# A change to a kernel

A Trainium2 kernel in raw Bass. Each change is traced through the code before it is run; then its result is given, and at the end why.

## The inputs

From the reference program:

~~~python
D_MODEL = 1024
BATCH = 1
SEQ = 512
DEPTH = 1
MEM_LEN = 256
H_MEM = 4
MEM_HD = 128
MEM_WIDTH = H_MEM * MEM_HD
Q_BLOCK = 128
H_MLA = 8
MLA_NOPE = 64
MLA_ROPE = 32
MLA_V = 64
Q_LORA = 384
KV_LORA = 256
ROPE_THETA = 10000.0
MLA_WIDTH = H_MLA * MLA_V
H_FOX = 8
FOX_HD = 64
FOX_WIDTH = H_FOX * FOX_HD
MIX_WIDTH = MLA_WIDTH + FOX_WIDTH
IN_SIZES = (Q_LORA, KV_LORA, MLA_ROPE, FOX_WIDTH, FOX_WIDTH, FOX_WIDTH, H_FOX)
IN_COLS = Q_LORA + KV_LORA + MLA_ROPE + 3 * FOX_WIDTH + H_FOX
D_FF = -(-(8 * D_MODEL) // (3 * 256)) * 256
EPS = 1e-6
kernel_name = "hymba_style_mla_fox_hybrid"
_drawn_inputs = setup_inputs
def setup_inputs(seed: int = 0) -> dict:
    key = jax.random.key(seed)
    ks = jax.random.split(key, 24)
    def dense(k, shape, fan_in):
        return jax.random.normal(k, shape, jnp.float32) * (fan_in ** -0.5)
    def gain(k, shape):
        return 1.0 + 0.02 * jax.random.normal(k, shape, jnp.float32)
    return {
        "x": jax.random.normal(ks[0], (BATCH, SEQ, D_MODEL), jnp.float32),
        "mem": jax.random.normal(ks[1], (BATCH, MEM_LEN, D_MODEL), jnp.float32),
        "mix_norm_g": gain(ks[2], (DEPTH, D_MODEL)),
        "w_in": dense(ks[3], (DEPTH, D_MODEL, IN_COLS), D_MODEL),
        "cq_norm_g": gain(ks[4], (DEPTH, Q_LORA)),
        "ckv_norm_g": gain(ks[5], (DEPTH, KV_LORA)),
        "w_uq": dense(ks[6], (DEPTH, Q_LORA, H_MLA * (MLA_NOPE + MLA_ROPE)), Q_LORA),
        "w_ukv": dense(ks[7], (DEPTH, KV_LORA, H_MLA * (MLA_NOPE + MLA_V)), KV_LORA),
        "forget_bias": jax.random.uniform(ks[8], (DEPTH, H_FOX), jnp.float32, 2.0, 6.0),
        "mla_out_g": gain(ks[9], (DEPTH, MLA_WIDTH)),
        "fox_out_g": gain(ks[10], (DEPTH, FOX_WIDTH)),
        "w_out": dense(ks[11], (DEPTH, MIX_WIDTH, D_MODEL), MIX_WIDTH),
        "mem_q_norm_g": gain(ks[12], (DEPTH, D_MODEL)),
        "mem_kv_norm_g": gain(ks[13], (DEPTH, D_MODEL)),
        "w_mq": dense(ks[14], (DEPTH, D_MODEL, MEM_WIDTH), D_MODEL),
        "w_mkv": dense(ks[15], (DEPTH, D_MODEL, 2 * MEM_WIDTH), D_MODEL),
        "w_mo": dense(ks[16], (DEPTH, MEM_WIDTH, D_MODEL), MEM_WIDTH),
        "ffn_norm_g": gain(ks[17], (DEPTH, D_MODEL)),
        "w_gate": dense(ks[18], (DEPTH, D_MODEL, D_FF), D_MODEL),
        "w_up": dense(ks[19], (DEPTH, D_MODEL, D_FF), D_MODEL),
        "w_down": dense(ks[20], (DEPTH, D_FF, D_MODEL), D_FF),
        "final_norm_g": gain(ks[21], (D_MODEL,)),
    }
def setup_inputs(seed=0):
    import zlib
    import numpy as np
    out = dict(_drawn_inputs(seed))
    spreads = {}
    factors = {'cq_norm_g': 5.555,
     'ckv_norm_g': 3.524,
     'mla_out_g': 5.284,
     'fox_out_g': 5.096,
     'mem_q_norm_g': 8.0,
     'mem_kv_norm_g': 8.0,
     'ffn_norm_g': 5.162,
     'final_norm_g': 2.74}
    for name, (base, spread) in spreads.items():
        noise = np.random.default_rng([zlib.crc32(name.encode()), seed]).standard_normal(out[name].shape)
        drawn = base * np.exp(spread * noise) if base else spread * noise
        out[name] = __import__('jax').numpy.asarray(drawn.astype(out[name].dtype))
    for name, factor in factors.items():
        out[name] = (out[name] * factor).astype(out[name].dtype)
    return out
~~~

## The kernel

This version passes the check below. Parts that the changes do not touch are left out, as marked.

~~~python
from contextlib import ExitStack
import numpy as np
import concourse.bass as bass
from concourse import mybir
F32 = mybir.dt.float32
F32R = mybir.dt.float32r
BF16 = mybir.dt.bfloat16
ALU = mybir.AluOpType
ACT = mybir.ActivationFunctionType
AX = mybir.AxisListType
P = 128
D = 1024
SEQ = 512
MEM = 256
NT = SEQ // P
NM = MEM // P
KD = D // P
NH = 8
HD = 64
ROPE = 32
QK = HD + ROPE
Q_LORA = 384
KV_LORA = 256
CQ, CKV = Q_LORA // P, KV_LORA // P
H_MEM = 4
MEM_HD = 128
D_FF = 2816
NF = D_FF // P
HALF = 512
EPS = 1e-6
SLOT = 1024
TILE_ORDER = (3, 2, 0, 1)
RAW = 3
SPLIT = 2
MLA_SCALE = float(QK) ** -0.5
FOX_SCALE = float(HD) ** -0.5
MEM_SCALE = float(MEM_HD) ** -0.5
MASKED = 1e30
P_OFF = [0, 128, 384, 768]
P_COLS = 1280
NC_LAT = CQ + CKV
RF = ROPE + NH
MEMT_SLOT = (0, 6)
MEM_SQUARE_SLOT = 3
SLOTS = 3
def fitted(fam):
    plan = {}
    names, first = [("cT", c) for c in range(NC_LAT - 1)], 0
    if fam == 1:
        names, first = [("mk", h) for h in range(H_MEM)], 8 * SLOTS - 4 * H_MEM
        for m in range(NM):
            for half in range(2):
                plan[MEMT_SLOT[m] + half] = (("memT", m, half), 3)
    room, n = 8 * SLOTS - first, 4 * len(names)
    plan.update({first + q * room // n: (names[q // 4], q % 4) for q in range(n)})
    return plan
C_CQ, C_CKV, C_ROPE, C_QF, C_KF, C_VF, C_F = 0, 384, 640, 672, 1184, 1696, 2208
MEM_STEPS = ([("mq", 0), ("mq", 1), ("MS", 0), ("mq", 2), ("MPT", 0), ("MS", 1), ("mq", 3), ("MPV", 0), ("MPT", 1),
              ("MS", 2), ("MPV", 1), ("mo", 0, 0, 0), ("mo", 0, 0, 1), ("MPT", 2), ("MS", 3), ("MPV", 2),
              ("mo", 0, 0, 2), ("mo", 0, 0, 3), ("MPT", 3), ("MPV", 3)]
             + [("mo", 0, 2, t) for t in range(NT)] + [("mo", 1, k, t) for t in range(NT) for k in (0, 2)])
OUT_BANKS = [(4, 5, 7, 0), (1, 2, 3, 6)] * 2
class Banks:
    def __init__(self):
        self.turns = [0] * 8
        self.hi_turns = [0] * 8
        self.use = {}
    def add(self, key, bank, split=False):
        self.turns[bank] += 1
        if split:
            self.hi_turns[bank] += 1
        self.use[key] = (bank, self.turns[bank], self.hi_turns[bank])
def plan_banks():
    bk = Banks()
    for t in range(NT):
        for half in range(2):
            bk.add(("xT", t, half), 2 * t + half, True)
    for t in range(NT):
        bk.add(("vf", t), t, True)
    bk.add(("rf",), 4)
    for t in range(NT):
        bk.add(("qf", t), 4 + t)
    bk.add(("rft",), 0)
    bk.add(("cum",), 0)
    for t in range(NT):
        bk.add(("kf", t), t)
    s_turn = [0]
    def attention(heads):
        first, last = heads[0], heads[-1]
        plan = fitted(first // NH)
        def scores(g, i):
            bk.add(("S", g, i), s_turn[0] % 2)
            if i == 2:
                bk.use[("S", g, 0)] = bk.use[("S", g, 2)]
            s_turn[0] += 1
        def transposed(g, part):
            bk.add(("PT", g, part), (2, 3, 6)[part], True)
        def qkt(g):
            bk.add(("QT", g), 4, True)
            bk.add(("KT", g), 5, True)
        def fit(g, slot):
            name, quarter = plan.get((g - first) * SLOTS + slot, (None, 0))
            if name and (quarter == 0 or name[0] == "memT"):
                bk.add(name, 7, True)
        qkt(first)
        for g in heads:
            scores(g, 3)
            scores(g, 2)
            fit(g, 0)
            if g < last:
                qkt(g + 1)
            if g > first + 1:
                bk.add(("PV", g - 2), 6, True)
            if g > first:
                transposed(g - 1, 0)
            scores(g, 1)
            fit(g, 1)
            if g > first:
                transposed(g - 1, 1)
                transposed(g - 1, 2)
            fit(g, 2)
        bk.add(("PV", last - 1), 6, True)
        if first == 0:
            bk.add(("cT", NC_LAT - 1), 7, True)
        else:
            for t in range(NT):
                bk.add(("out", 0, t), OUT_BANKS[0][t])
        for part in range(3):
            transposed(last, part)
        bk.add(("PV", last), 6, True)
    attention(list(range(NH)))
    bk.add(("cssq",), 7)
    for t in range(NT):
        for n in range(2):
            bk.add(("uq", t, n), 2 * t + n)
    for t in range(NT):
        for n in range(2):
            bk.add(("ukv", t, n), 2 * t + n, True)
    bk.add(("ssq", 0), 6)
    attention(list(range(NH, 2 * NH)))
    for stage in range(1, 4):
        if stage == 2:
            bk.add(("ssq", 1), 4)
        for t in range(NT):
            bk.add(("out", stage, t), OUT_BANKS[stage][t])
    for m in range(NM):
        bk.add(("mv", m), m, True)
    for t in range(NT):
        for half in range(2):
            bk.add(("h1T", t, half), (2 * t + half + 2) % 8, True)
    for step in MEM_STEPS:
        if step[0] == "mq":
            bk.add(step, 4 + step[1], True)
        elif step[0] == "MS":
            for u in range(2):
                bk.add(("MS", step[1], u), u)
        elif step[0] == "MPT":
            for j in range(NM):
                bk.add(("MPT", step[1], j), 2 + j, True)
        elif step[0] == "MPV":
            bk.add(step, 2, True)
        elif step[0] == "mo" and step[2] == 0:
            bk.add(("mo", step[1], step[3]), 4 * (1 - step[1]) + step[3])
    for t in range(NT):
        for half in range(2):
            bk.add(("h2T", t, half), (2 * t + half) % 8, True)
    for f in range(NF):
        bk.add(("gate", f), 2 * (f % 4))
        bk.add(("up", f), 2 * (f % 4) + 1)
    for t in range(NT):
        for n in range(2):
            bk.add(("down", t, n), 2 * t + n)
    return bk.use
def build(nc, a, out):
    use = plan_banks()
    with ExitStack() as ctx:
        def sb(name, shape, dt=F32):
            return ctx.enter_context(nc.sbuf_tensor(name, shape, dt))
        def sem(name):
            return ctx.enter_context(nc.semaphore(name))
        w_raw = sb("w_raw", [P, RAW, SLOT])
        w_hi = sb("w_hi", [P, SPLIT, SLOT], F32R)
        w_lo = sb("w_lo", [P, SPLIT, SLOT], F32R)
        xt_hi = sb("xt_hi", [P, KD, SEQ], F32R)
        xt_lo = sb("xt_lo", [P, KD, SEQ], F32R)
        resid = sb("resid", [P, NT, D])
        work = sb("work", [P, 2, D])
        nat = sb("nat", [P, 2 * NT * NH * QK])
        arena = sb("arena", [P, NF * 2 * HALF], F32R)
        ident = sb("ident", [P, P])
        ident_bf = sb("ident_bf", [P, P], BF16)
        mask_bf = sb("mask_bf", [P, P], BF16)
        upto = sb("upto", [P, P])
        ones = sb("ones", [P, P])
        rope_tab = sb("rope_tab", [P, 2, NT, ROPE])
        rope_a = sb("rope_a", [P, NT, ROPE])
        rope_b = sb("rope_b", [P, NT, ROPE])
        krf = sb("krf", [P, NT, ROPE + NH])
        kro = sb("kro", [P, NT, ROPE])
        fbias = sb("fbias", [P, NH])
        fz = sb("fz", [P, NT, NH])
        fa = sb("fa", [P, NT, NH])
        fe = sb("fe", [P, NT, NH])
        fl = sb("fl", [P, NT, NH])
        logf = sb("logf", [P, NT, NH])
        g_out = sb("g_out", [P, NH])
        g_lat = sb("g_lat", [P, NC_LAT])
        q_scale = sb("q_scale", [P, NT])
        NNORM = 4 + 4 + 4 + 8 + 2 + 4 + 4 + 4
        ssq = sb("ssq", [P, NNORM])
        msq = sb("msq", [P, NNORM])
        rstd = sb("rstd", [P, NNORM])
        neg_half = sb("neg_half", [P, 4])
        neg_max = sb("neg_max", [P, 2 * NH, NT])
        row_sum = sb("row_sum", [P, 2 * NH, NT])
        row_inv = sb("row_inv", [P, 2 * NH, NT])
        resid_flat = resid[:, :, :].rearrange("p t n -> p (t n)")
        work_flat = work[:, :, :].rearrange("p t n -> p (t n)")
        nat_q = nat[:, 0:NT * NH * QK].rearrange("p (t h c) -> p t h c", t=NT, h=NH)
        nat_k = nat[:, NT * NH * QK:].rearrange("p (t h c) -> p t h c", t=NT, h=NH)
        g_mix = nat[:, 0:D]
        x_rows = [work[:, 0, :], work[:, 1, :], nat[:, D:2 * D], nat[:, 2 * D:3 * D]]
        lat_acc = resid_flat[:, 2560:3584].rearrange("p (f n) -> p f n", f=2)
        lat_tmp = resid_flat[:, 3584:4096]
        mem_row = resid_flat[:, 2560:3584]
        q_cos, q_sin = (resid_flat[:, i * NT * NH * ROPE:(i + 1) * NT * NH * ROPE].rearrange(
            "p (t h c) -> p t h c", t=NT, h=NH) for i in range(2))
        rf_t = resid_flat[0:RF, 0:SEQ]
        sq_acc = work_flat[:, 0:HALF]
        g_memkv = [resid_flat[:, 3584:4096], work_flat[:, HALF:2 * HALF]]
        sq_tmp = work_flat[:, 2 * HALF:4 * HALF].rearrange("p (f n) -> p f n", f=2)
        h_rows = [work[:, 0, :], work[:, 1, :], nat[:, 0:D], nat[:, D:2 * D]]
        g_memq, g_ffn, g_final = (nat[:, 2048 + i * D:3072 + i * D] for i in range(3))
        silu_buf = nat[:, 0:2 * HALF].rearrange("p (s n) -> p s n", s=2)
        h_buf = nat[:, 2 * HALF:4 * HALF].rearrange("p (s n) -> p s n", s=2)
        def region(start, *dims):
            n = int(np.prod(dims))
            ap = arena[:, start:start + n]
            if len(dims) == 2:
                ap = ap.rearrange("p (a b) -> p a b", a=dims[0])
            return ap
        qt_hi, qt_lo, kt_hi, kt_lo = (region(i * 1024, 2, HALF) for i in range(4))
        pt_hi, pt_lo = region(4096, 2, P_COLS), region(6656, 2, P_COLS)
        ct_hi, ct_lo = region(9216, NC_LAT, HALF), region(11776, NC_LAT, HALF)
        vm_hi, vm_lo = xt_hi[:, 0:4, :], xt_lo[:, 0:4, :]
        vf_hi, vf_lo = region(14336, NT, HALF), region(16384, NT, HALF)
        of_hi, of_lo = region(18432, NT, HALF), region(20480, NT, HALF)
        om_hi, om_lo = vf_hi, vf_lo
        mt_hi, mt_lo = (x[:, 4:8, :].rearrange("p a (b n) -> p (a b) n", b=2) for x in (xt_hi, xt_lo))
        mem_junk = [region(start, 1, D)[:, 0, :] for start in (6656, 12288)]
        mk_hi, mk_lo = region(9216, H_MEM, MEM), region(10240, H_MEM, MEM)
        mv_hi, mv_lo = region(11264, NM, HALF), region(12288, NM, HALF)
        mq_hi, mq_lo = region(0, H_MEM, HALF), region(2048, H_MEM, HALF)
        mp_hi, mp_lo = region(18432, 4, HALF), region(20480, 4, HALF)
        mo_hi, mo_lo = region(14336, H_MEM, HALF), region(16384, H_MEM, HALF)
        ht_hi, ht_lo = region(0, NF, HALF), region(NF * HALF, NF, HALF)
        bank = [ctx.enter_context(nc.psum_tensor(f"bank{i}", [P, HALF], F32)) for i in range(8)]
        bank_full = [sem(f"bank_full{i}") for i in range(8)]
        bank_hi = [sem(f"bank_hi{i}") for i in range(8)]
        bank_free = [sem(f"bank_free{i}") for i in range(8)]
        x_loaded = [sem(f"x_loaded{t}") for t in range(NT)]
        x_again = sem("x_again")
        consts_loaded = sem("consts_loaded")
        g_mix_loaded = sem("g_mix_loaded")
        mem_loaded = [sem(f"mem_loaded{m}") for m in range(NM)]
        late_loaded = sem("late_loaded")
        w_loaded = [sem(f"w_loaded{i}") for i in range(RAW)]
        w_hi_done = sem("w_hi_done")
        w_lo_done = sem("w_lo_done")
        w_used = sem("w_used")
        consts_made = sem("consts_made")
        nat_cleared = sem("nat_cleared")
        ssq_ready = sem("ssq_ready")
        rstd_ready = sem("rstd_ready")
        xn_ready = sem("xn_ready")
        forget_z = sem("forget_z")
        forget_l = sem("forget_l")
        logf_ready = sem("logf_ready")
        krope_nat = sem("krope_nat")
        max_ready = sem("max_ready")
        exp_done = sem("exp_done")
        inv_ready = sem("inv_ready")
        probs_ready = sem("probs_ready")
        sq_ready = sem("sq_ready")
        sq_added = sem("sq_added")
        lat_sq_ready = sem("lat_sq_ready")
        lat_sq_added = sem("lat_sq_added")
        q_scale_ready = sem("q_scale_ready")
        qrope_nat = sem("qrope_nat")
        resid_done = sem("resid_done")
        silu_done = sem("silu_done")
        h_done = sem("h_done")
        h_hi_done = sem("h_hi_done")
        h_lo_done = sem("h_lo_done")
        stored = sem("stored")
        act_chain = sem("act_chain")
        dve_chain = sem("dve_chain")
        pool_chain = sem("pool_chain")
        def rows(w):
            return w.rearrange("(k p) n -> p k n", p=P)
        slabs = []
        def slab(key, *pieces):
            slabs.append((key, pieces))
# ... lines 304 to 337 left out
        NS = len(slabs)
# ... lines 339 to 368 left out
        def slab_cols(n):
            return slabs[n][1][0][0] * slabs[n][1][0][1]
        def split_of(key, k, c0, c1):
            n = number[key]
            width = slabs[n][1][0][1]
            s = slice(k * width + c0, k * width + c1)
            return w_hi[:, n % SPLIT, s], w_lo[:, n % SPLIT, s]
        N_X, N_CQ, N_CKV, N_OUT, N_MEM, N_H1, N_H2, N_H3 = 0, 4, 8, 12, 20, 22, 26, 30
        def ssq_step(col):
            return col + 1 if col < N_CQ else col - 15
        def norm_step(col):
            if col < N_CQ:
                return col + 1
            steps = {N_CQ: 5, N_CKV: 6, N_MEM: 7, N_OUT: 8, N_MEM + 1: 9, N_OUT + 4: 10}
            return steps[col] if col in steps else col - 11
        XN_X, XN_MEM, XN_H1, XN_H2, XN_H3 = 0, 4, 8, 12, 16
        def score_col(i):
            return 3 * P if i == 0 else 0
        def squares_added(g):
            return 3 * (g // NH) + (g % NH) // 2
        block = ctx.enter_context(nc.Block())
        @block.sync
        def _(sp):
            def load_slab(n):
                key, pieces = slabs[n]
                slot = n % RAW
                if n >= RAW:
                    sp.wait_ge(w_lo_done, n - RAW + 1)
                for kk, width, c0, c1, src in pieces:
                    dst = w_raw[:, slot, 0:kk * width].rearrange("p (k n) -> p k n", k=kk)[:, :, c0:c1]
                    if isinstance(src, tuple):
                        dst = dst[:, 4 * src[0]:4 * src[0] + 4, :]
                        src = src[1]
                    sp.dma_start(dst, src).then_inc(w_loaded[slot], 16)
# ... lines 403 to 410 left out
            sp.dma_start(g_out[:, 0:4], a["fox_out_g"][0].rearrange("(c p) -> p c", p=P),
                         allow_slow_non_contiguous=True).then_inc(consts_loaded, 16)
            sp.dma_start(g_out[:, 4:8], a["mla_out_g"][0].rearrange("(c p) -> p c", p=P),
                         allow_slow_non_contiguous=True).then_inc(consts_loaded, 16)
            for g, name, n in ((g_lat[:, 0:CQ], "cq_norm_g", CQ), (g_lat[:, CQ:], "ckv_norm_g", CKV)):
                sp.dma_start(g, a[name][0].rearrange("(c p) -> p c", p=P),
                             allow_slow_non_contiguous=True).then_inc(consts_loaded, 16)
            def load_mem(m):
                sp.dma_start(mem_row, a["mem"][0, m * P:(m + 1) * P, :]).then_inc(mem_loaded[m], 16)
# ... lines 420 to 439 left out
            sp.dma_start(g_final, a["final_norm_g"].partition_broadcast(P)).then_inc(late_loaded, 16)
            b, n_turn, _ = use[("PT", 2 * NH - 1, 2)]
            sp.wait_ge(bank_full[b], n_turn)
            sp.dma_start(resid[:, :, :], a["x"][0].rearrange("(t p) n -> p t n", p=P)).then_inc(x_again, 16)
# ... lines 444 to 465 left out
            def link(ins):
                chain[0] += 1
                ins.then_inc(pool_chain, 1)
                pool.wait_ge(pool_chain, chain[0])
            def make_rstd(col, width, dim):
                if N_CQ <= col < N_MEM:
                    b, n, _ = use[("cssq",) if col < N_OUT else ("ssq", (col - N_OUT) // 4)]
                    pool.wait_ge(bank_free[b], n)
                else:
                    pool.wait_ge(ssq_ready, ssq_step(col))
                c = slice(col, col + width)
                link(pool.tensor_scalar(msq[:, c], ssq[:, c], 1.0 / dim, EPS, ALU.mult, ALU.add))
                pool.tensor_tensor(rstd[:, c], msq[:, c], neg_half[:, 0:width], ALU.pow).then_inc(rstd_ready, 1)
# ... lines 479 to 487 left out
            def normalise(g, i):
                pool.wait_ge(inv_ready, 3 * g + {3: 1, 2: 2, 0: 2, 1: 3}[i])
                s = (g % 2) * P_COLS + P_OFF[i]
                p = resid_flat[:, s:s + P * (i + 1)]
                pool.tensor_scalar(p, p, row_inv[:, g, i:i + 1], None, ALU.mult).then_inc(probs_ready, 1)
            def add_squares(g):
                pair = (g % NH) // 2
                if g % 2 == 0 or pair == 0:
                    return
                pool.wait_ge(sq_ready, g + 1)
                n = squares_added(g)
                if n > 1:
                    pool.wait_ge(sq_added, n - 1)
                pool.tensor_tensor(sq_acc, sq_acc, sq_tmp[:, pair % 2, :], ALU.add).then_inc(sq_added, 1)
            def add_latent_squares(c):
                if c in (0, CQ):
                    return
                pool.wait_ge(lat_sq_ready, c + 1)
                if c > 1:
                    pool.wait_ge(lat_sq_added, 1)
                if c > CQ:
                    pool.wait_ge(lat_sq_added, 2)
                acc = lat_acc[:, 0 if c < CQ else 1, :]
                pool.tensor_tensor(acc, acc, lat_tmp, ALU.add).then_inc(lat_sq_added, 1)
# ... lines 512 to 540 left out
        def _(act):
            chain = [0]
            def full(key):
                b, n, _ = use[key]
                act.wait_ge(bank_full[b], n)
                return b
            def take_hi(key, dst, rows_=slice(0, P), cols=slice(0, HALF), scale=1.0, view=None):
                b = full(key)
                src = bank[b][rows_, cols]
                if view:
                    src = view(src)
                act.activation(dst, src, ACT.Copy, scale=scale).then_inc(bank_hi[b], 1)
            def summed(key):
                b, n, _ = use[key]
                act.wait_ge(bank_free[b], n)
            def split_slab(n):
                if n >= NS:
                    return
                cols = slab_cols(n)
                act.wait_ge(w_loaded[n % RAW], loads_upto[n])
                if n >= SPLIT:
                    act.wait_ge(*released[n - SPLIT])
                act.activation(w_hi[:, n % SPLIT, 0:cols], w_raw[:, n % RAW, 0:cols], ACT.Copy).then_inc(w_hi_done, 1)
            def square_rows(src, junk, col):
                act.activation(junk, src, ACT.Square, accum_out=ssq[:, col:col + 1]).then_inc(ssq_ready, 1)
            def take_transposed_half(name, t, half, hi):
                take_hi((name, t, half), hi[:, 4 * half:4 * half + 4, t * P:(t + 1) * P],
                        view=lambda s: s.rearrange("p (c n) -> p c n", c=4))
            def take_transposed(name, t, hi):
                for half in range(2):
                    take_transposed_half(name, t, half, hi)
            def eat(key):
                if number[key] >= 1:
                    split_slab(number[key] + 1)
# ... lines 575 to 612 left out
            def exp_scores(g, i):
                b, n, _ = use[("S", g, i)]
                act.wait_ge(max_ready, 4 * g + {3: 1, 2: 3, 0: 3, 1: 4}[i])
                s = (g % 2) * P_COLS + P_OFF[i]
                w, c = P * (i + 1), score_col(i)
                ins = act.activation(resid_flat[:, s:s + w], bank[b][:, c:c + w], ACT.Exp, scale=-1.0,
                                     bias=neg_max[:, g, i:i + 1], accum_out=row_sum[:, g, i:i + 1])
                if i != 2:
                    ins.then_inc(bank_free[b], 1)
            def pt_hi_half(g, part):
                lo, hi = ((0, 512), (512, 1024), (1024, 1280))[part]
                take_hi(("PT", g, part), pt_hi[:, g % 2, lo:hi], cols=slice(0, hi - lo))
            def attention(first, last, o_hi):
                def qk_hi(g):
                    take_hi(("QT", g), qt_hi[0:QK, g % 2, :], rows_=slice(0, QK))
                    take_hi(("KT", g), kt_hi[0:QK, g % 2, :], rows_=slice(0, QK))
# ... lines 629 to 642 left out
                def fit(g, slot):
                    n = (g - first) * SLOTS + slot
                    name, quarter = plan.get(n, (None, 0))
                    if name and name[0] == "memT":
                        take_transposed_half(*name, mt_hi)
                    elif name:
                        fit_product(name, quarter)
                    if first and n == MEM_SQUARE_SLOT:
                        act.wait_ge(mem_loaded[1], 16)
                        square_rows(mem_row, mem_junk[1], N_MEM + 1)
# ... lines 653 to 691 left out
                else:
                    for k in (4, 6):
                        eat(("out", 0, k))
                for part in range(3):
                    pt_hi_half(last, part)
                head_out(last)
            def take_ssq(fam):
                b = full(("ssq", fam))
                act.activation(ssq[:, N_OUT + 4 * fam:N_OUT + 4 * fam + 4], bank[b][:, 0:4],
                               ACT.Copy).then_inc(bank_free[b], 1)
# ... lines 702 to 775 left out
            def act_ffn(f):
                b, n, _ = use[("gate", f)]
                act.wait_ge(bank_full[b], n)
                if f >= 2:
                    act.wait_ge(h_done, f - 1)
                act.activation(silu_buf[:, f % 2, :], bank[b][:, :], ACT.Silu).then_inc(silu_done, 1)
                act.wait_ge(h_done, f + 1)
                act.activation(ht_hi[:, f, :], h_buf[:, f % 2, :], ACT.Copy).then_inc(h_hi_done, 1)
# ... lines 784 to 796 left out
        def _(dve):
            chain = [0]
            def link(ins):
                chain[0] += 1
                ins.then_inc(dve_chain, 1)
                dve.wait_ge(dve_chain, chain[0])
            def take_lo(key, dst, hi, rows_=slice(0, P), cols=slice(0, HALF), scale=None, view=None):
                b, n, m = use[key]
                dve.wait_ge(bank_hi[b], m)
                src = bank[b][rows_, cols]
                if view:
                    src = view(src)
                if scale is None:
                    dve.tensor_tensor(dst, src, hi.bitcast(F32), ALU.subtract).then_inc(bank_free[b], 1)
                else:
                    dve.scalar_tensor_tensor(dst, src, scale, hi.bitcast(F32), ALU.mult,
                                             ALU.subtract).then_inc(bank_free[b], 1)
            def split_slab(n):
                if n >= NS:
                    return
                cols = slab_cols(n)
                dve.wait_ge(w_hi_done, n + 1)
                dve.tensor_tensor(w_lo[:, n % SPLIT, 0:cols], w_raw[:, n % RAW, 0:cols],
                                  w_hi[:, n % SPLIT, 0:cols].bitcast(F32), ALU.subtract).then_inc(w_lo_done, 1)
            def eat(key):
                if number[key] >= 1:
                    split_slab(number[key] + 1)
            def norm_rows(dst, src, col, gain):
                dve.wait_ge(rstd_ready, norm_step(col))
                return dve.scalar_tensor_tensor(dst, src, rstd[:, col:col + 1], gain, ALU.mult, ALU.mult)
            def take_transposed_half(name, t, half, hi, lo):
                s = (slice(None), slice(4 * half, 4 * half + 4), slice(t * P, (t + 1) * P))
                take_lo((name, t, half), lo[s], hi[s], view=lambda x: x.rearrange("p (c n) -> p c n", c=4))
            def take_transposed(name, t, hi, lo):
                for half in range(2):
                    take_transposed_half(name, t, half, hi, lo)
# ... lines 833 to 876 left out
            def negated_max(g, i):
                b, n, _ = use[("S", g, i)]
                dve.wait_ge(bank_full[b], n)
                c = score_col(i)
                dve.tensor_reduce(neg_max[:, g, i:i + 1], bank[b][:, c:c + P * (i + 1)], AX.X,
                                  ALU.min).then_inc(max_ready, 1)
            def invert(g, i):
                b, n, _ = use[("S", g, i)]
                dve.wait_ge(bank_free[b], n)
                c = slice(0, 3, 2) if i == 2 else slice(i, i + 1)
                dve.reciprocal(row_inv[:, g, c], row_sum[:, g, c]).then_inc(inv_ready, 1)
            def pt_lo_half(g, part):
                lo, hi = ((0, 512), (512, 1024), (1024, 1280))[part]
                take_lo(("PT", g, part), pt_lo[:, g % 2, lo:hi], pt_hi[:, g % 2, lo:hi], cols=slice(0, hi - lo))
            def attention(first, last, o_hi, o_lo):
                def qk_lo(g):
                    r = slice(0, QK)
                    take_lo(("QT", g), qt_lo[r, g % 2, :], qt_hi[r, g % 2, :], rows_=r)
                    take_lo(("KT", g), kt_lo[r, g % 2, :], kt_hi[r, g % 2, :], rows_=r)
                def head_out(g):
                    r = slice(HD * (g % 2), HD * (g % 2) + HD)
                    c = (g % NH) // 2
                    take_lo(("PV", g), o_lo[r, c, :], o_hi[r, c, :], rows_=r, scale=g_out[r, g // 2:g // 2 + 1])
                plan = fitted(first // NH)
                def fit(g, slot):
                    n = (g - first) * SLOTS + slot
                    name, quarter = plan.get(n, (None, 0))
                    if name and name[0] == "memT":
                        take_transposed_half(*name, mt_hi, mt_lo)
                    elif name:
                        fit_product(name, quarter)
                    if first and n == MEM_SQUARE_SLOT + 1:
                        norm_memory(1)
                def fit_product(name, quarter):
                    if quarter == 3:
                        c = name[1]
                        if name[0] == "mk":
                            take_lo(name, mk_lo[:, c, :], mk_hi[:, c, :], cols=slice(0, MEM))
                        else:
                            take_lo(name, ct_lo[:, c, :], ct_hi[:, c, :], scale=g_lat[:, c:c + 1])
# ... lines 917 to 946 left out
                else:
                    for k in (4, 6):
                        eat(("out", 0, k))
                for part in range(3):
                    pt_lo_half(last, part)
                head_out(last)
            def norm_memory(m):
                for h in range(2):
                    s = slice(h * HALF, (h + 1) * HALF)
                    norm_rows(mem_row[:, s], mem_row[:, s], N_MEM + m, g_memkv[h]).then_inc(xn_ready, 1)
# ... lines 957 to 1050 left out
            def dve_ffn(f):
                b, n, _ = use[("up", f)]
                bg = use[("gate", f)][0]
                dve.wait_ge(bank_full[b], n)
                dve.wait_ge(silu_done, f + 1)
                if f >= 2:
                    dve.wait_ge(h_lo_done, f - 1)
                    dve.wait_ge(h_hi_done, f - 1)
                dve.tensor_tensor(h_buf[:, f % 2, :], bank[b][:, :], silu_buf[:, f % 2, :], ALU.mult).then_inc(h_done, 1)
                dve.wait_ge(h_hi_done, f + 1)
                dve.tensor_tensor(ht_lo[:, f, :], h_buf[:, f % 2, :], ht_hi[:, f, :].bitcast(F32),
                                  ALU.subtract).then_inc(h_lo_done, 1)
# ... lines 1063 to 1086 left out
        def _(pe):
            def claim(key):
                b, n, _ = use[key]
                if n > 1:
                    pe.wait_ge(bank_free[b], n - 1)
                return b
            def ready(key):
                b, n, _ = use[key]
                pe.wait_ge(bank_free[b], n)
            def product(dst, a_hi, a_lo, b_hi, b_lo, first, last):
                pe.matmul(dst, a_hi, b_hi, start=first, stop=False, skip_group_check=True)
                pe.matmul(dst, a_hi, b_lo, start=False, stop=False, skip_group_check=True)
                return pe.matmul(dst, a_lo, b_hi, start=False, stop=last, skip_group_check=True)
            def slab_ready(key):
                pe.wait_ge(w_lo_done, number[key] + 1)
            def transpose_half(name, t, half, src):
                b = claim((name, t, half))
                for c in range(4):
                    mm = pe.transpose(bank[b][:, c * P:(c + 1) * P],
                                      src[:, (4 * half + c) * P:(4 * half + c + 1) * P], ident[:, :])
                mm.then_inc(bank_full[b], 1)
            def transpose_rows(name, t, src):
                for half in range(2):
                    transpose_half(name, t, half, src)
# ... lines 1111 to 1134 left out
            def in_projection(name, tile_ready=None, after_first=None):
                tokens_times_weights([(name, k) for k in range(0, KD, 2)], lambda t, n: (name, t), xt_hi, xt_lo,
                                     HALF, list(range(KD)), tile_ready=tile_ready, after_first=after_first)
            def transposed_ready(name, t):
                ready((name, t, 0))
                ready((name, t, 1))
# ... lines 1141 to 1151 left out
            def rf_transposes():
                ready(("rf",))
                b = claim(("rft",))
                for t in range(NT):
                    mm = pe.transpose(bank[b][:, RF * t:RF * (t + 1)], rf_t[:, t * P:(t + 1) * P], ident[0:RF, 0:RF])
                mm.then_inc(bank_full[b], 1)
# ... lines 1158 to 1160 left out
            for t in range(NT):
                for u in range(t + 1):
                    mm = pe.matmul(bank[b][:, t * NH:(t + 1) * NH], upto[:, :] if u == t else ones[:, :],
                                   logf[:, u, :], start=(u == 0), stop=(u == t), skip_group_check=True)
            mm.then_inc(bank_full[b], 1)
            in_projection("kf")
            def weights_times_tokens(key, chunks, cols, rhs_hi, rhs_lo, where=slice(0, SEQ)):
                b = use[key][0]
                for k in chunks:
                    wh, wl = split_of(key, k, 0, P)
                    mm = product(bank[b][:, cols], wh, wl, rhs_hi[:, k, where], rhs_lo[:, k, where], k == 0,
                                 k == KD - 1)
                return mm
            def attention(first, last, v_hi, v_lo):
                def qk_transposes(g):
                    h = g % NH
                    for name, src in (("QT", nat_q), ("KT", nat_k)):
                        b = claim((name, g))
                        for t in range(NT):
                            mm = pe.transpose(bank[b][0:QK, t * P:(t + 1) * P], src[:, t, h, :], ident[:, :])
                        mm.then_inc(bank_full[b], 1)
                def scores(g, *tiles):
# ... lines 1183 to 1186 left out
                    for i in tiles:
# ... lines 1188 to 1190 left out
                        product(bank[b][:, c:c + w], qt_hi[0:QK, g % 2, q], qt_lo[0:QK, g % 2, q],
                                kt_hi[0:QK, g % 2, k], kt_lo[0:QK, g % 2, k], True, False)
                        mm = pe.matmul(bank[b][:, c + i * P:c + w], ident_bf[:, :], mask_bf[:, :], start=False,
                                       stop=True, skip_group_check=True)
                    mm.then_inc(bank_full[b], 1)
                def probs_transposes(g, part):
                    if part == 0:
                        pe.wait_ge(probs_ready, 4 * (g + 1))
                    b = claim(("PT", g, part))
                    blocks = (((0, 0), (1, 0), (2, 0), (3, 0)), ((1, 1), (2, 1), (3, 1), (3, 3)),
                              ((2, 2), (3, 2)))[part]
                    for n, (i, j) in enumerate(blocks):
                        s = (g % 2) * P_COLS + P_OFF[i] + j * P
                        mm = pe.transpose(bank[b][:, n * P:(n + 1) * P], resid_flat[:, s:s + P], ident[:, :])
                    mm.then_inc(bank_full[b], 1)
                def values(g):
                    b = claim(("PV", g))
                    c = (g % NH) // 2
                    for part in range(3):
                        ready(("PT", g, part))
                    for j, s in enumerate((0, 512, 1024, 896)):
                        w = SEQ - P * j
                        vs = slice(c * P, (c + 1) * P)
                        mm = product(bank[b][:, P * j:SEQ], v_hi[:, j, vs], v_lo[:, j, vs],
                                     pt_hi[:, g % 2, s:s + w], pt_lo[:, g % 2, s:s + w], j == 0, j == NT - 1)
                    mm.then_inc(bank_full[b], 1)
                plan = fitted(first // NH)
                def fit(g, slot):
                    name, quarter = plan.get((g - first) * SLOTS + slot, (None, 0))
                    if not name:
                        return
                    if name[0] == "memT":
                        if name[2] == 0:
                            pe.wait_ge(xn_ready, XN_MEM + 2 * (name[1] + 1))
                        transpose_half(*name, mem_row)
                        return
                    fit_product(name, quarter)
# ... lines 1228 to 1264 left out
                else:
                    out_projection(0)
                for part in range(3):
                    probs_transposes(last, part)
                values(last)
            def out_projection(stage):
                fam = stage // 2
                tokens_times_weights([("out", stage, k) for k in ((4, 6) if stage < 2 else (0, 2))],
                                     lambda t, n: ("out", stage, t), *((of_hi, of_lo), (om_hi, om_lo))[fam],
                                     HALF, [0, 1, 2, 3])
            def sum_over_features(b, col, squares):
                for t in range(NT):
                    mm = pe.matmul(bank[b][:, col + t:col + t + 1], squares[:, t * P:(t + 1) * P], ones[:, 0:1],
                                   start=True, stop=True)
                return mm
            def sum_squares(fam):
                b = claim(("ssq", fam))
                pe.wait_ge(sq_added, 3 * (fam + 1))
                sum_over_features(b, 0, sq_acc).then_inc(bank_full[b], 1)
# ... lines 1284 to 1290 left out
            def latents_ready(t):
                if t == 0:
                    for c in range(NC_LAT):
                        ready(("cT", c))
                if t == NT - 1:
                    b = claim(("cssq",))
                    pe.wait_ge(lat_sq_ready, NC_LAT)
                    pe.wait_ge(lat_sq_added, NC_LAT - 2)
                    sum_over_features(b, 0, lat_acc[:, 0, :])
                    sum_over_features(b, 4, lat_acc[:, 1, :]).then_inc(bank_full[b], 1)
# ... lines 1301 to 1335 left out
            def with_all_tokens(key, name=None):
                if name is None:
                    weights_times_tokens(key, range(KD), slice(0, SEQ), xt_hi, xt_lo
                                         ).then_inc(bank_full[use[key][0]], 1)
                    return
                for half in range(2):
                    transposed_ready(name, 2 * half)
                    transposed_ready(name, 2 * half + 1)
                    s = slice(256 * half, 256 * half + 256)
                    mm = weights_times_tokens(key, range(KD), s, xt_hi, xt_lo, where=s)
                mm.then_inc(bank_full[use[key][0]], 1)
            for step in MEM_STEPS:
# ... lines 1348 to 1352 left out
                elif kind == "MS":
                    ready(("mq", h))
                    ready(("mk", h))
                    for u in range(2):
                        b = claim(("MS", h, u))
                        for i in range(2):
                            q = slice((2 * u + i) * P, (2 * u + i + 1) * P)
                            mm = product(bank[b][:, i * MEM:(i + 1) * MEM], mq_hi[:, h, q], mq_lo[:, h, q],
                                         mk_hi[:, h, :], mk_lo[:, h, :], True, True)
                        mm.then_inc(bank_full[b], 1)
                elif kind == "MPT":
# ... lines 1364 to 1399 left out
            def claim_gate(f):
                if f >= 4:
                    pe.wait_ge(silu_done, f - 3)
                    pe.wait_ge(h_done, f - 3)
# ... lines 1404 to 1421 left out
            def down(k, t):
                ts = slice(t * P, (t + 1) * P)
                for n in range(2):
                    b = use[("down", t, n)][0]
                    mm = product(bank[b][:, :], ht_hi[:, k, ts], ht_lo[:, k, ts],
                                 *split_of(("down", k), 0, n * HALF, (n + 1) * HALF), k == 0, k == NF - 1)
                    if k == NF - 1:
                        mm.then_inc(bank_full[b], 1)
                    elif t == (1 if k == 0 else NT - 1) and n == 1:
                        mm.then_inc(w_used, 1)
# ... lines 1432 to 1450 left out
_INS = ["x", "mem", "mix_norm_g", "w_in", "cq_norm_g", "ckv_norm_g", "w_uq", "w_ukv", "forget_bias", "mla_out_g",
        "fox_out_g", "w_out", "mem_q_norm_g", "mem_kv_norm_g", "w_mq", "w_mkv", "w_mo", "ffn_norm_g", "w_gate",
        "w_up", "w_down", "final_norm_g"]
def rope_tables():
    inv = (1.0 / (np.float32(10000.0) ** (np.arange(0, ROPE, 2, dtype=np.float32) / np.float32(ROPE)))).astype(np.float32)
    ang = np.arange(SEQ, dtype=np.float32)[:, None] * inv[None, :]
    cos, sin = np.cos(ang).astype(np.float32), np.sin(ang).astype(np.float32)
    both = [np.concatenate([m, m], axis=1) for m in (cos, sin)]
    return np.stack(both)
def kernel(**inputs):
# ... lines 1461 to 1466 left out
    for name in _INS + ["rope"]:
        v = _np.ascontiguousarray(inputs[name]) if name != "rope" else rope_tables()
        arrays[f"in_{name}_dram"] = v
        aps[name] = nc.dram_tensor(f"in_{name}_dram", v.shape, _mybir.dt.from_np(v.dtype), kind="ExternalInput").ap()
    out = nc.dram_tensor("out_0_dram", (1, SEQ, D), _mybir.dt.float32, kind="ExternalOutput").ap()
# ... lines 1472 to 1475 left out
~~~

## The check

Each version is built for the chip and then run in the instruction-level simulator with its race detector on. The run must end, and the outputs must be finite and agree with the reference within bounds. A version can fail by a data race, a semaphore race, a deadlock, NaN or inf, wrong values, a read of memory that it has not written, or a refusal by the build. The simulator fills memory that was never written with NaN and refuses most reads of bytes that still belong to an earlier tile.

## Change 1, to the kernel above

~~~diff
--- before.py
+++ after.py
@@ -94,7 +94,7 @@
                 bk.use[("S", g, 0)] = bk.use[("S", g, 2)]
             s_turn[0] += 1
         def transposed(g, part):
-            bk.add(("PT", g, part), (2, 3, 6)[part], True)
+            bk.add(("PT", g, part), (2, 3, 5)[part], True)
         def qkt(g):
             bk.add(("QT", g), 4, True)
             bk.add(("KT", g), 5, True)
~~~

### Trace

1. The diff has one hunk. In `transposed`, inside `plan_banks`, the bank of `("PT", g, 2)` goes from 6 to 5. It moves one turn per head, and one `bank_hi` turn, from PSUM bank 6 to bank 5. `bank_full`, `bank_hi` and `bank_free` of both banks are renumbered through `use`. No shape, SBUF buffer or column range changes.

2. Legality: `probs_transposes` writes part 2 as two fp32 128x128 blocks, columns 0 to 255 of `bank[b]`. Bank 5 is `[P, HALF]` F32 like bank 6, so the operand fits one 2 KiB bank.

3. Turns on bank 5, walked through `plan_banks`:
   - `("xT",2,1)` is 1 and `("qf",1)` is 2.
   - Family 0 has eight KT and eight PT part 2, which are turns 3 to 18.
   - `("uq",2,1)` is 19 and `("ukv",2,1)` is 20.
   - Family 1: KT8 is 21, KT9 22, KT10 23, PT8 24, KT11 25, PT9 26, and so on to KT15 33, PT13 34, PT14 35.
   - Then comes `bk.add(("out", 0, t), OUT_BANKS[0][t])` with `(4, 5, 7, 0)`, so `("out",0,1)` is 36.
   - Then `transposed(last, part)` makes PT15 part 2 turn 37.

4. Does a middle head hold? At g=10 the plan gives KT11 turn 25 and PT9 turn 26. PE's claim of PT9 waits `bank_free[5] >= 25`, which comes from `take_lo(("KT", g), ...)`, itself behind `bank_hi[5]` from `qk_hi`. That works if ACT and DVE take KT11 before PT9. The loop bodies that set this order are left out, so this place stays undecided. The opposite order would block, not race.

5. Bank 6 loses its PT turns and keeps PV. `values` waits `ready(("PT", g, part))` and `claim(("PV", g))`, both read from `use`, so they follow the new numbers. SP's wait for `x_again`, `sp.wait_ge(bank_full[b], n_turn)`, also follows and becomes `bank_full[5] >= 37`.

6. Last head of family 1, PE side. The printed order is `out_projection(0)`, then `probs_transposes(last, part)` for parts 0, 1, 2, then `values(last)`. Part 2 calls `claim(("PT", 15, 2))`, which is `pe.wait_ge(bank_free[5], 36)`. Turn 36 is `("out",0,1)`, so its result must have been evacuated first. Before the change part 2 claimed bank 6, whose previous user was PV14. Who evacuates `("out",0,1)`, and when?

7. PSUM can be read here only by ACT or DVE: the Trainium skill (PSUM page) states that GpSimd and DMA cannot touch it. ACT's printed tail is `for k in (4, 6): eat(("out", 0, k))`, then `pt_hi_half(last, part)` for three parts, then `head_out(last)`. DVE's tail is the same with `pt_lo_half`. `eat` only calls `split_slab(number[key] + 1)`; nothing in it reads a PSUM bank or increments `bank_free`.

8. Could the evacuation stand before those `eat` calls? `out_projection(0)` consumes slabs `("out",0,4)` and `("out",0,6)`. Assuming slabs are numbered in the order they are eaten, the second is split by `eat(("out",0,4))`, on ACT and then on DVE. The product cannot be complete before that, and an evacuation placed earlier would block by itself. So it comes after `pt_hi_half(15, 2)` on ACT, or after `pt_lo_half(15, 2)` on DVE.

9. Following the waits: ACT's `pt_hi_half(15,2)` waits `bank_full[5] >= 37`. DVE's `pt_lo_half(15,2)` waits for the `bank_hi[5]` increment which that ACT instruction gives (count 34). PE gives `bank_full[5]` 37 only after `bank_free[5] >= 36`. That increment lies behind the blocked instruction on ACT or DVE, so the three queues wait on each other.

10. A second cycle may exist. `resid_flat` holds the probabilities until PT15 is transposed, and `x` is reloaded into `resid` only after `bank_full[5]` reaches 37. If the left-out evacuation adds into `resid`, it needs `x_again` as well. Those lines are not shown; step 9 does not need them.

11. Does anything fail earlier? Bank 5 accesses remain ordered by claim, full, hi and free counts with unique turns, so no race or unwritten read follows from the renumbering. The only earlier doubt is step 4, and it too would be a hang. The forecast is a deadlock, at latest at head 15: PE waits at `claim(("PT", 15, 2))` for bank 5, still occupied by `("out",0,1)`.

Verdict before the run: it deadlocks (chance of passing: 3 in 100).

### Result

The version deadlocked.

~~~text
DeadlockException: Deadlock detected!
simulate(): machine quiescent with 14 timeline(s) still parked — deadlock:
  Core 0: ACT waits for PE, PE waits for DVE, DVE waits for ACT.
  Core 0: ACT is stuck at I-1156 (Activation, kernel.py:552): bank_full5 (Sem105) is 36 and must be >= 37. PE I-4644 (Matmult, kernel.py:1204) would add 1, but comes 1 instruction after I-4643, where PE is stuck; 11 more instructions would add to it.
  Core 0: PE is stuck at I-4643 (Matmult, kernel.py:1204): bank_free5 (Sem121) is 35 and must be >= 36. DVE I-2227 (TensorTensor, kernel.py:810) would add 1, but DVE is stuck at it; 6 more instructions would add to it.
  Core 0: DVE is stuck at I-2227 (TensorTensor, kernel.py:810): bank
~~~

## Trying a fix

Steps 6 to 9 found it: PE is stuck at I-4643 with `bank_free5` at 35, needing 36; ACT needs `bank_full5` 37, and DVE is stuck at I-2227, its count cut off. `("out", 0, 1)` must leave bank 5; exchanging it with stage 1's bank 1 keeps adjacent stages disjoint.

~~~diff
--- before.py
+++ after.py
@@ -60,5 +60,5 @@
               ("mo", 0, 0, 2), ("mo", 0, 0, 3), ("MPT", 3), ("MPV", 3)]
              + [("mo", 0, 2, t) for t in range(NT)] + [("mo", 1, k, t) for t in range(NT) for k in (0, 2)])
-OUT_BANKS = [(4, 5, 7, 0), (1, 2, 3, 6)] * 2
+OUT_BANKS = [(4, 1, 7, 0), (5, 2, 3, 6)] * 2
 class Banks:
     def __init__(self):
~~~

`("PT", 15, 2)` becomes turn 36 of bank 5 and waits only for PT14. `("out", 0, 1)` follows `("S", 15, 1)` on bank 1, freed by an exponential that must precede ACT's printed tail. `("out", 1, 0)` follows PT15 on bank 5, freed by `pt_lo_half`. Later claims follow `use`. The run already passed the middle heads. What remains is a left-out evacuation order or a fixed bank number, which seems unlikely. Chance of passing: 92 in 100.

The patched version passed the check.

The run confirms the exchange under this check; the patched version was not run on a chip. It cures the fault: part 2 stays in bank 5, and no wait is dropped. Because the pair is repeated, stages 2 and 3 exchange banks 1 and 5 as well. The waits change: `("out", 0, 1)` now needs `("S", 15, 1)` freed, and `("out", 1, 0)` needs `pt_lo_half(15, 2)`, for which `values(last)` already waits. The forecast left evacuations that are not printed as an open risk.

## Why change 1 failed

The deciding rule is in the code: `claim` needs the bank's previous turn freed, so that release must not stand behind an instruction that waits for the new turn. The first kernel was protected because part 2 sat in bank 6, after PV14, and stage 0 does not use that bank. A chip would hang too (not run): the Trainium skill's page on hangs names unsatisfiable semaphore waits.

The trace in hindsight. Steps 6 to 9 decided it. The turns (36, 37) and the `bank_hi` count of 34 recount correctly.

Step 8 assumed the slab numbering, and the evacuation lines are left out. The result settles the doubt of step 4: PE reached head 15, so every middle head got through. Step 10's second cycle, through `x_again`, stays unproven as an extra cause. The patched version does not have it: PT15 part 2 is turn 36 there and no longer waits for stage 0's result, so `x` can be reloaded first.

To carry over. When a PSUM result moves to another bank in a planned turn order, list that bank's neighbours turn by turn, the last head and the stage that overlaps it included. Check that the previous user's release does not stand behind an instruction that waits, directly or through another queue, for the new turn, such as the new user's own evacuation on ACT or DVE.
